# A change to a kernel

A Trainium2 kernel in raw Bass for eight cores. Each change is traced through the code before it is run; then its result is given, and at the end why.

## The inputs

From the reference program:

~~~python
D_MODEL = 1024
BATCH = 1
SEQ = 1024
DEPTH = 1
DN_HEADS = 8
DN_HEAD_DIM = 128
DN_WIDTH = DN_HEADS * DN_HEAD_DIM
DN_CONV = 4
DN_CHUNK = 64
SB_HEADS = 8
SB_HEAD_DIM = 128
SB_WIDTH = SB_HEADS * SB_HEAD_DIM
SB_BLOCK = 128
D_FF = 2816
FFN_CONV = 3
EPS = 1e-6
DN_QKV_END = 3 * DN_WIDTH
DN_A_END = DN_QKV_END + DN_HEADS
DN_B_END = DN_A_END + DN_HEADS
DN_G_END = DN_B_END + DN_WIDTH
SB_QKV_END = DN_G_END + 3 * SB_WIDTH
IN_WIDTH = SB_QKV_END + 2 * D_MODEL
SPLIT_IDX = (DN_QKV_END, DN_A_END, DN_B_END, DN_G_END, SB_QKV_END)
kernel_name = 'hybrid_gdn_stickbreak_convffn'
_drawn_inputs = setup_inputs
def setup_inputs(seed: int = 0) -> dict:
    key = jax.random.key(seed)
    ks = jax.random.split(key, 20)
    L = DEPTH
    nrm = lambda k, shape, fan_in: jax.random.normal(k, shape, jnp.float32) * (fan_in ** -0.5)
    gain = lambda k, shape: 1.0 + 0.02 * jax.random.normal(k, shape, jnp.float32)
    x = jax.random.normal(ks[0], (BATCH, SEQ, D_MODEL), jnp.float32)
    norm1_w = gain(ks[1], (L, D_MODEL))
    w_in = nrm(ks[2], (L, D_MODEL, IN_WIDTH), D_MODEL)
    dn_conv_w = nrm(ks[3], (L, DN_CONV, 3 * DN_WIDTH), DN_CONV)
    dn_A_log = jnp.log(jax.random.uniform(ks[4], (L, DN_HEADS), jnp.float32, 1.0, 16.0))
    dt = jnp.exp(jax.random.uniform(ks[5], (L, DN_HEADS), jnp.float32, np.log(1e-3), np.log(1e-1)))
    dn_dt_bias = dt + jnp.log(-jnp.expm1(-dt))
    dn_norm_w = gain(ks[6], (L, DN_HEAD_DIM))
    w_proj_dn = nrm(ks[7], (L, DN_WIDTH, D_MODEL), DN_WIDTH)
    w_proj_sb = nrm(ks[8], (L, SB_WIDTH, D_MODEL), SB_WIDTH)
    w_out = nrm(ks[9], (L, D_MODEL, D_MODEL), D_MODEL)
    norm2_w = gain(ks[10], (L, D_MODEL))
    ffn_w_up = nrm(ks[11], (L, D_MODEL, 2 * D_FF), D_MODEL)
    ffn_conv_w = nrm(ks[12], (L, FFN_CONV, 2 * D_FF), FFN_CONV)
    ffn_w_down = nrm(ks[13], (L, D_FF, D_MODEL), D_FF)
    norm_f_w = gain(ks[14], (D_MODEL,))
    return {'x': x, 'norm1_w': norm1_w, 'w_in': w_in, 'dn_conv_w': dn_conv_w,
            'dn_A_log': dn_A_log, 'dn_dt_bias': dn_dt_bias, 'dn_norm_w': dn_norm_w,
            'w_proj_dn': w_proj_dn, 'w_proj_sb': w_proj_sb, 'w_out': w_out,
            'norm2_w': norm2_w, 'ffn_w_up': ffn_w_up, 'ffn_conv_w': ffn_conv_w,
            'ffn_w_down': ffn_w_down, 'norm_f_w': norm_f_w}
def setup_inputs(seed=0):
    import zlib
    import numpy as np
    out = dict(_drawn_inputs(seed))
    spreads = {}
    factors = {'norm1_w': 3.724, 'dn_norm_w': 8.0, 'norm2_w': 12.62, 'norm_f_w': 8.264}
    for name, (base, spread) in spreads.items():
        noise = np.random.default_rng([zlib.crc32(name.encode()), seed]).standard_normal(out[name].shape)
        drawn = base * np.exp(spread * noise) if base else spread * noise
        out[name] = __import__('jax').numpy.asarray(drawn.astype(out[name].dtype))
    for name, factor in factors.items():
        out[name] = (out[name] * factor).astype(out[name].dtype)
    return out
~~~

## The kernel

This version passes the check below. Parts that the changes do not touch are left out, as marked.

~~~python
from contextlib import ExitStack
import numpy as np
import concourse.bass as bass
from concourse import mybir
P = 128
CORES = 8
F32 = mybir.dt.float32
F32R = mybir.dt.float32r
BF16 = mybir.dt.bfloat16
ALU = mybir.AluOpType
ACT = mybir.ActivationFunctionType
EPS = 1e-6
BIG = 1e30
HEADS = 8
HALF = 512
LEVELS = 7
FFN_TAPS = 3
DN_TAPS = 4
HALO = FFN_TAPS - 1
OWN = P + HALO
QOWN = OWN + DN_TAPS - 1
O0 = P - HALO
def numbered(names):
    return {name: i + 1 for i, name in enumerate(names)}
# ... lines 25 to 29 left out
DN_V, DN_K, SB_V, SB_K = range(4)
DN_Q, DN_G, SB_Q = range(3)
# ... lines 32 to 38 left out
PARTS = projection_parts()
# ... lines 40 to 42 left out
PART_SLOT = [t for t, parts in enumerate(PARTS_IN_SLOT) for _ in range(parts)]
HALF_DONE = {(u, half): t for (u, half, k), t in zip(PARTS, PART_SLOT) if k == 7}
OWN_DONE = {u: t for (u, half, k), t in zip(PARTS, PART_SLOT) if half is None}
CONV_START = {(u, half): HALF_DONE[u, half] + 1 for u in (DN_V, DN_K) for half in (0, 1)}
Q_CONV = max(OWN_DONE[DN_Q] + 1, CONV_START[DN_K, 1] + DN_TAPS)
def delta_steps():
# ... lines 49 to 52 left out
    for level in range(1, LEVELS):
        pe += [f"P{level}", f"X{level}", f"Y{level}"]
        act += [f"P{level}", f"K{level}"]
        dve += [f"X{level}", f"Y{level}"]
# ... lines 57 to 62 left out
    dve += ["no", "fo"]
    return numbered(pe), numbered(act), numbered(dve), numbered(pool)
D_PE, D_ACT, D_DVE, D_POOL = delta_steps()
SCANS = 4
A_PE = numbered(["v0", "v1", "z", "hz", "t1", "t0", "ht", "o"])
# ... lines 68 to 75 stand in the diff
    return h * len(table) + table[name]
def build(nc, x_t, norm1, w_frame, w_own, w_ab, conv, a_log, dt_bias, dn_norm, w_tail, norm2,
          ffn_conv, norm_f, out):
    KB, T = x_t.shape[1], x_t.shape[2]
    D = KB * P
    TB = T // P
    FB = ffn_conv.shape[1] // 2
    SCALE = float(P) ** -0.5
    OWN_FIRST = T - OWN
    HKEYS = T - P
# ... lines 86 to 90 left out
    DOWN_RING = 3
    DOWN_LAG = 2
    whole = ExitStack()
    with whole:
        def sem(name):
            return whole.enter_context(nc.semaphore(name))
        def sb(name, shape, dt=F32, ctx=whole):
            return ctx.enter_context(nc.sbuf_tensor(name, shape, dt))
        identf, ones = sb("identf", [P, P]), sb("ones", [P, P])
        identb = sb("identb", [P, P], BF16)
        eps, eps_q = sb("eps", [P, 1]), sb("eps_q", [P, 1])
        n1_own = sb("n1_own", [P, KB, QOWN])
        x_own = sb("x_own", [P, KB, OWN])
        rstd_rows = sb("rstd_rows", [P, T])
        o_dn, o_sb = sb("o_dn", [P, HEADS, OWN]), sb("o_sb", [P, HEADS, OWN])
        w_raw = [sb(f"w_raw{i}", [P, KB, P]) for i in (0, 1)]
        w_hi = [sb(f"w_hi{i}", [P, KB, P], F32R) for i in (0, 1)]
        w_lo = [sb(f"w_lo{i}", [P, KB, P], F32R) for i in (0, 1)]
        wo = [sb(f"wo{i}", [P, KB, P]) for i in range(OWN_RING)]
        scratch = sb("scratch", [P, KB, T])
        xs = [scratch[:, i, :] for i in range(KB)]
        X, Y, Y2, C0, C1, dec, vb, kd = xs
        Cs, Ys = [C0, C1], [Y, Y2]
        R = sb("R", [P, T // 2])
        ck, nk, nv, sig = (sb(n, [P, T]) for n in ("ck", "nk", "nv", "sig"))
        pre = sb("pre", [P, DN_TAPS - 1 + T])
        nsk, nsv = sb("nsk", [P, T]), sb("nsv", [P, T])
        sv = sb("sv", [P, TB, P])
        keep, beta = C1, X
        aT = sb("aT", [P, TB, OWN])
        hkeep, hbeta = C0[0:HALO, 0:HKEYS], Y2[0:HALO, 0:HKEYS]
        nq, eg = sb("nq", [P, 2 * P]), sb("eg", [P, 2 * P])
# ... lines 123 to 129 left out
        sums, logs, rows = sb("sums", [P, 2, TB]), sb("logs", [P, 2, TB]), sb("rows", [P, 3, TB])
        inv = sb("inv", [P, TB])
        G, BETA, NBEG, EGL, EGLAST = range(5)
        tab = sb("tab", [P, HEADS, 5, TB])
        cwt = sb("cwt", [P, HEADS, 3, DN_TAPS])
# ... lines 135 to 137 left out
        level_mask = sb("level_mask", [P, LEVELS, P], BF16)
        psum = whole.enter_context(nc.psum_tensor("psum", [P, 8, HALF], F32))
        gemm_bank = [psum[:, 0, :], psum[:, 1, :]]
        z_bank = psum[:, 2:4, :].rearrange("p b n -> p (b n)")
        z_pair = [psum[:, 2, :], psum[:, 3, :]]
# ... lines 143 to 149 stand in the diff
        gemm_halves, gemm_read = sem("gemm_halves"), sem("gemm_read")
        own_landed = [sem(f"own_landed{i}") for i in range(OWN_RING)]
        own_done, own_read = sem("own_done"), sem("own_read")
        conv_taps, q_taps = sem("conv_taps"), sem("q_taps")
        sigmoids, silus = sem("sigmoids"), sem("silus")
        delta_products, delta_act = sem("delta_products"), sem("delta_act")
        delta_vec, delta_pool = sem("delta_vec"), sem("delta_pool")
        attn_products, attn_act = sem("attn_products"), sem("attn_act")
        attn_vec, attn_pool = sem("attn_vec"), sem("attn_pool")
        gates_done, x_rstd = sem("gates_done"), sem("x_rstd")
        def chunk(n):
            return slice(n * P, (n + 1) * P)
        def halves(i):
            return slice(i * HALF, (i + 1) * HALF)
        def unit(h, u):
            return BIG_UNITS * h + u
        def own_unit(h, u):
            return OWN_UNITS * h + u
        def head_of(h, u):
            head = h - 1 if u == SB_K else h
            return head if 0 <= head < HEADS else None
        def load_unit(sp, U):
            if U >= 2:
                sp.wait_ge(hi_split, U - 1)
                sp.wait_ge(lo_split, U - 1)
            sp.dma_start(w_raw[U % 2][:, :, :], w_frame[U]).then_inc(raw_landed[U % 2], 16)
        def load_own(sp, O):
            if O >= OWN_RING:
                sp.wait_ge(own_done, O - OWN_RING + 1)
            sp.dma_start(wo[O % OWN_RING][:, :, :], w_own[O]).then_inc(own_landed[O % OWN_RING], 16)
# ... lines 180 to 191 stand in the diff
            made = []
            for u in range(BIG_UNITS):
                if head_of(h, u) is None:
                    continue
                U = unit(head_of(h, u), u) + 2
                if t == HALF_DONE[u, 1] + 1 and U < BIG_UNITS * HEADS:
                    made.append(U)
            return made
# ... lines 200 to 206 stand in the diff
                               start=(k == 0), stop=(k == KB - 1))
            if ks[-1] == KB - 1:
                mm.then_inc(own_done, 1)
        def first_tap(v, y, products, w, width, taps):
            v.scalar_tensor_tensor(out=y, in0=products, scalar=w[:, DN_TAPS - 1:DN_TAPS], in1=width,
                                   op0=ALU.mult, op1=ALU.mult).then_inc(taps, 1)
        def conv_tap(v, y, x, w, j, taps, value):
# ... lines 214 to 220 stand in the diff
                if half is None:
                    if u == DN_Q and h:
                        pe.wait_ge(attn_act, step(h - 1, A_ACT, "hbeta"))
# ... lines 224 to 244 stand in the diff
                if u in CONVOLVED and t == done + 5:
                    y, name, _ = CONVOLVED[u]
                    act.wait_ge(conv_taps, step(h, CONVS, f"{name}{half}3"))
                    if h or u == DN_K or half:
                        act.wait_ge(silus, silus_before(h, name, half))
                    act.activation(sig[:, halves(half)], y[:, halves(half)], ACT.Sigmoid).then_inc(sigmoids, 1)
            for u, done in OWN_DONE.items():
                O = own_unit(h, u)
                if u == DN_Q and t == Q_CONV + 4:
# ... lines 254 to 257 left out
                if u == DN_G and t == G_SIG:
                    act.wait_ge(own_read, O + 1)
                    act.wait_ge(silus, step(h, SILUS, "q"))
                    act.activation(sig_o[:, :], ng[h % 2][:, :], ACT.Sigmoid).then_inc(sigmoids, 1)
        G_SIG = max(OWN_DONE[DN_G] + 2, Q_CONV + 5)
# ... lines 263 to 266 left out
        def normed(v, dst, products, width, signal):
            v.tensor_tensor(dst, products, rstd_rows[:, T - width:T], ALU.mult).then_inc(signal, 1)
        def vec_project(v, h, t):
            for (u, half), done in HALF_DONE.items():
                head = head_of(h, u)
# ... lines 272 to 286 stand in the diff
                    dst = pre[:, DN_TAPS - 1 + half * HALF:DN_TAPS - 1 + (half + 1) * HALF]
                else:
# ... lines 289 to 295 stand in the diff
                    continue
                v.wait_ge(own_done, O + 1)
                if u == DN_Q:
                    first_tap(v, nq[:, O0:2 * P], own_bank(O, QOWN)[:, DN_TAPS - 1:QOWN], cwt[:, h, 0, :],
                              rstd_rows[:, T - OWN:T], q_taps)
                    if h:
                        v.wait_ge(q_taps, DN_TAPS * h)
                    normed(v, pre_q[:, :], own_bank(O, QOWN), QOWN, own_read)
# ... lines 304 to 309 left out
            for (u, half), first in CONV_START.items():
                y, name, row = CONVOLVED[u]
# ... lines 312 to 314 left out
                if j == 1:
                    v.wait_ge(gemm_read, 2 * unit(h, u) + half + 1)
# ... lines 317 to 320 left out
            if 1 <= j < DN_TAPS and h < HEADS:
                if j == 1:
                    v.wait_ge(own_read, own_unit(h, DN_Q) + 1)
# ... lines 324 to 359 left out
        def pe_delta(pe, h, t):
            def turn(i, bank, src):
                for q in range(4):
                    tr = pe.transpose(bank[:, chunk(q)], src[:, chunk(4 * i + q)], identf[:, :])
                tr.then_inc(delta_products, 1)
            def as_rows(bank, table, chunks):
                for q, n in enumerate(chunks):
                    tr = pe.transpose(bank[:, chunk(q)], table[:, n:n + 1].to_broadcast([P, P]), identf[:, :])
# ... lines 368 to 375 left out
            if t == 1:
# ... lines 377 to 380 left out
                for q in (0, 1):
                    tr = pe.transpose(dbank[0][:, chunk(q)], nq[:, chunk(q)], identf[:, :])
# ... lines 383 to 395 left out
            if t == 7:
                for i in (0, 1):
                    pe.wait_ge(delta_vec, step(h, D_DVE, f"D{i}"))
                    for q in range(4):
                        mm = pe.matmul(z_pair[i][:, chunk(q)], ck[:, chunk(4 * i + q)], ck[:, chunk(4 * i + q)],
                                       start=True, stop=True)
                    mm.then_inc(delta_products, 1)
            if t == 8:
                for n, cols in OWN_COLS.items():
                    mm = pe.matmul(dbank[0][:, 2 * P + cols.start:2 * P + cols.stop], ck[:, chunk(n)], nq[:, cols],
# ... lines 406 to 414 left out
            if part == 0:
# ... lines 416 to 420 left out
                for n in range(TB):
                    rows_, q = placed(n)
                    mm = pe.matmul(dbank[0][rows_, first(q)], Cs[level % 2][:, first(n)], y[:, second(n)], start=True, stop=True)
                mm.then_inc(delta_products, 1)
                for q in range(TB // 2):
                    tr = pe.transpose(dbank[1][:, chunk(q)], y[:, chunk(q)], identf[:, :])
                tr.then_inc(delta_products, 1)
            if part == 1:
                pe.wait_ge(delta_act, step(h, D_ACT, f"P{level}"))
                pe.wait_ge(delta_vec, step(h, D_DVE, f"X{level}"))
                for q in range(TB // 2):
                    mm = pe.matmul(dbank[1][:, chunk(q)], X[:, chunk(q)], R[:, chunk(q)], start=True, stop=True)
# ... lines 433 to 629 left out
        def pe_attn(pe, h, t):
            if t == V_SLOT:
                pe.wait_ge(gemm_read, 2 * unit(h, SB_V) + 2)
                pe.wait_ge(delta_vec, step(h, D_DVE, "L1"))
                for i in (0, 1):
                    for q in range(4):
                        tr = pe.transpose(z_pair[i][:, chunk(q)], nsv[:, chunk(4 * i + q)], identf[:, :])
                    tr.then_inc(attn_products, 1)
            if t == Z_SLOT:
# ... lines 639 to 643 left out
                pe.matmul(z_bank[:, T - P:T], identb[:, :], z_mask[:, :], start=False, stop=True,
                          skip_group_check=True).then_inc(attn_products, 1)
            if t == Z_SLOT + 4:
# ... lines 647 to 650 left out
                pe.matmul(z_bank[0:HALO, HKEYS - P:HKEYS], identb[:, O0:P], z_mask[:, :], start=False, stop=True,
                          skip_group_check=True).then_inc(attn_products, 1)
            for r, slot in SHARES_TURN.items():
                if t == slot:
                    pe.wait_ge(attn_pool, step(h, A_POOL, f"a{r}"))
                    for j in range(4 * r, 4 * r + 4):
                        tr = pe.transpose(side_bank[r][:, chunk(j % 4)], beta[:, chunk(j)], identf[:, :])
                    tr.then_inc(attn_products, 1)
            if t == HALO_SLOT + 8:
                pe.wait_ge(attn_pool, step(h, A_POOL, "ha"))
                pe.wait_ge(attn_act, step(h, A_ACT, "t0"))
                for j in range(HB):
                    tr = pe.transpose(t_bank[:, HALO * j:HALO * (j + 1)], hbeta[:, chunk(j)], identf[0:HALO, 0:HALO])
                tr.then_inc(attn_products, 1)
            if t == HALO_SLOT + 10:
                pe.wait_ge(attn_vec, step(h, A_DVE, "ht"))
                for j in range(TB):
                    mm = pe.matmul(ao_bank[:, 0:OWN], sv[:, j, :], aT[:, j, :], start=(j == 0), stop=(j == TB - 1))
# ... lines 669 to 693 left out
        def vec_attn(v, h, t):
            def scan(k, i, names):
# ... lines 696 to 701 left out
                v.tensor_tensor_scan(piece, piece, piece, k[:, first + w:first + w + 1] if i else 1.0,
                                     ALU.mult, ALU.bypass).then_inc(attn_vec, 1)
# ... lines 704 to 713 left out
        def pool_attn(pool, h, t):
            def shares(k, b, first, last):
                pool.tensor_tensor(b[:, first:last], b[:, first:last], k[:, first + 1:last + 1], ALU.mult).then_inc(attn_pool, 1)
            for r, done in ((1, SCANS // 2), (0, SCANS)):
                if t == Z_SLOT + done + 1 - r:
                    pool.wait_ge(attn_act, step(h, A_ACT, f"beta{r}"))
                    pool.wait_ge(attn_vec, step(h, A_DVE, f"scan{done - 1}"))
                    shares(keep, beta, r * HALF, min((r + 1) * HALF, T - 1))
# ... lines 722 to 725 left out
        LAST_SLOTS = HALF_DONE[SB_K, 1] + 2
        def first_slots(h):
            return LAST_SLOTS if h == HEADS - 1 else SLOTS
        frame_ctx = ExitStack()
        with frame_ctx:
# ... lines 731 to 760 stand in the diff
                    load_unit(sp, 0)
                    sp.dma_start(n1w, norm1).then_inc(c_norm, 16)
# ... lines 763 to 769 stand in the diff
                    sp.dma_start(al_b, a_log[0:1, :].to_broadcast([P, HEADS])).then_inc(c_small, 16)
                    sp.dma_start(dnw[:, :], dn_norm).then_inc(c_small, 16)
                    sp.dma_start(cwt[:, :, :, :], conv).then_inc(c_small, 16)
                    for u in range(OWN_UNITS):
                        load_own(sp, own_unit(0, u))
                    sp.dma_start(x_own[:, :, :], x_t[:, :, OWN_FIRST:T]).then_inc(x_own_in, 16)
                    for h in range(HEADS):
                        if h:
                            load_unit(sp, unit(h, DN_V))
                            load_unit(sp, unit(h, DN_K))
                            for u in range(OWN_UNITS):
                                load_own(sp, own_unit(h, u))
                        load_unit(sp, unit(h, SB_V))
                        load_unit(sp, unit(h, SB_K))
                    for g in range(OWN_RING):
                        load_own(sp, FIRST_GATE + g)
                    sp.wait_ge(x_own_in, 16)
                @block.gpsimd
                def _(pool):
# ... lines 789 to 792 left out
                        pool.wait_ge(masks, count[0])
                    g = nc.gpsimd
                    done(g.memset(ones[:, :], 1.0))
                    done(g.memset(eps[:, :], EPS))
                    done(g.memset(eps_q[:, :], EPS * P))
# ... lines 798 to 812 stand in the diff
                    done(g.memset(pos_mask[:, :], 0.0))
                    done(g.affine_select(out=pos_mask[:, :], in_=pos_mask[:, :], compare_op=ALU.is_gt,
                                         fill=BIG, base=0, pattern=[[-1, P]], channel_multiplier=1))
                    done(g.memset(neg_mask[:, :], 0.0))
                    done(g.affine_select(out=neg_mask[:, :], in_=neg_mask[:, :], compare_op=ALU.is_ge,
                                         fill=-BIG, base=0, pattern=[[1, P]], channel_multiplier=-1))
                    done(g.tensor_copy(identb[:, :], identf[:, :]))
# ... lines 820 to 833 left out
                    for h in range(-1, HEADS):
                        for t in range(first_slots(h)):
# ... lines 836 to 838 left out
                            if h < HEADS - 1:
                                pool_project(pool, h + 1, t)
                            for U in splits_at(h + 1, t):
                                split_lo(pool, U)
# ... lines 843 to 907 stand in the diff
                        for t in range(first_slots(h)):
                            pe_attn(pe, h, t)
                            pe_delta(pe, h, t)
                            pe_project(pe, h + 1, t, n1_hi, n1_lo)
                @block.scalar
                def _(act):
                    act.wait_ge(masks, 3)
                    def high_part(half, k):
                        act.wait_ge(x_landed[KB * half + k], 16)
# ... lines 917 to 947 stand in the diff
                        act.wait_ge(tab_dve, TAB_DVE["negabs"])
                        act.activation(t2, t1, ACT.Exp).then_inc(tab_act, 1)
                        act.activation(ea, al_b, ACT.Exp).then_inc(tab_act, 1)
                        act.wait_ge(tab_act, TAB_ACT["exp"])
                        act.activation(t3, t2, ACT.Ln, bias=ones[:, 0:1]).then_inc(tab_act, 1)
                    def decays():
                        act.wait_ge(tab_dve, TAB_DVE["left"])
                        act.activation(t2, tab[:, :, G, :], ACT.Exp).then_inc(tab_act, 1)
                        act.activation(tab[:, :, EGL, :], t1, ACT.Exp).then_inc(tab_act, 1)
                        act.activation(tab[:, :, EGLAST, :],
                                       sum_bank[:, 64:128].rearrange("p (h n) -> p h n", h=HEADS),
                                       ACT.Exp).then_inc(tab_act, 1)
                        act.activation(tab[:, :, BETA, :], ab[:, HEADS:, :], ACT.Sigmoid).then_inc(tab_act, 1)
# ... lines 961 to 968 left out
                    for h in range(HEADS):
                        for t in range(first_slots(h)):
# ... lines 971 to 974 left out
                            for U in splits_at(h + 1, t):
                                split_hi(act, U)
                @block.vector
                def _(v):
                    v.memset(nq[:, 0:O0], 0.0).then_inc(pads, 1)
                    v.memset(R[:, :], 0.0).then_inc(pads, 1)
                    v.memset(aT[:, TB - 1, 0:HALO], 0.0).then_inc(pads, 1)
                    def low_part(half, k):
                        v.wait_ge(n_hi, KB * half + k + 1)
# ... lines 984 to 1009 stand in the diff
                        v.wait_ge(tab_dve, TAB_DVE["y"])
                        v.tensor_scalar(t1, y_ab, -1.0, None, ALU.mult).then_inc(tab_dve, 1)
                        v.wait_ge(tab_dve, TAB_DVE["neg"])
                        v.tensor_tensor(t1, t1, y_ab, ALU.min).then_inc(tab_dve, 1)
                        v.wait_ge(tab_act, TAB_ACT["ln"])
                        v.scalar_tensor_tensor(out=y_ab, in0=y_ab, scalar=0.0, in1=t3, op0=ALU.max,
                                               op1=ALU.add).then_inc(tab_dve, 1)
                        v.wait_ge(tab_dve, TAB_DVE["softplus"])
                        v.scalar_tensor_tensor(out=gstep.rearrange("p (h n) -> p h n", h=HEADS), in0=y_ab, scalar=-1.0,
                                               in1=ea.unsqueeze(2).to_broadcast([P, HEADS, TB]), op0=ALU.mult,
                                               op1=ALU.mult).then_inc(tab_dve, 1)
                    def decay_sums():
                        v.wait_ge(ab_sum, 4)
                        v.tensor_copy(tab[:, :, G, :], sum_bank[:, 0:64].rearrange("p (h n) -> p h n", h=HEADS)).then_inc(tab_dve, 1)
                        v.wait_ge(tab_dve, TAB_DVE["G"])
# ... lines 1025 to 1041 stand in the diff
                            decay_sums()
                        if t == SUMS_SLOT + 2:
                            v.wait_ge(tab_act, TAB_ACT["beta"])
                            v.scalar_tensor_tensor(out=tab[:, :, NBEG, :], in0=tab[:, :, BETA, :], scalar=-1.0, in1=t2,
                                                   op0=ALU.mult, op1=ALU.mult).then_inc(tab_dve, 1)
# ... lines 1047 to 1052 left out
        with tail_ctx:
# ... lines 1054 to 1112 left out
            with nc.Block() as block:
# ... lines 1114 to 1152 left out
                def _(pe):
                    def tail_unit(q, src, ks=range(KB), r=None):
# ... lines 1155 to 1157 left out
                        for k in ks:
                            mm = pe.matmul(tail_bank(q)[:, 0:OWN], w[:, k, :], src[:, k, :], start=(k == 0), stop=(k == KB - 1))
                        if ks[-1] == KB - 1:
                            mm.then_inc(tail_units, 1)
                    def down(f):
                        terms = ((a_hi, d_hi, a_high, down_hi), (a_hi, d_lo, a_high, down_lo), (a_lo, d_hi, a_low, down_hi))
                        for j, (a, w, a_made, w_made) in enumerate(terms):
# ... lines 1165 to 1167 left out
                            for i in (0, 1):
                                mm = pe.matmul(dbank[i], a[f % DOWN_RING][:, :], columns[:, halves(i)], start=(f == 0 and j == 0),
# ... lines 1170 to 1197 left out
                    def sum_squares(i, width, bank):
                        pe.wait_ge(sq_done, i + 1)
                        pe.matmul(bank[:, 0:width], ones[:, :], sq2[i % 2][:, 0:width], start=(i % KB == 0),
                                  stop=(i % KB == KB - 1)).then_inc(sq_summed, 1)
# ... lines 1202 to 1311 left out
    tokens, width = x.shape
# ... lines 1313 to 1337 left out
    width, dn = HEADS * P, 3 * HEADS * P
    ab = dn + 2 * HEADS
# ... lines 1340 to 1366 left out
~~~

## The check

Each version is built for the chip and then run in the instruction-level simulator with its race detector on. The run must end, and the outputs must be finite and agree with the reference within bounds. A version can fail by a data race, a semaphore race, a deadlock, NaN or inf, wrong values, a read of memory that it has not written, or a refusal by the build. The simulator fills memory that was never written with NaN and refuses most reads of bytes that still belong to an earlier tile. The race detector takes semaphore waits and drains, with what follows from them, as order. Queue order serves between TensorE's matmuls and transposes, except in the row-tile case below; on another engine it does not order a compute instruction's write after an earlier compute instruction's read, whatever the distance. It also counts as data races, when nothing orders them, two engines on one PSUM bank and 32-partition quadrant, reads included; two matmuls from different row tiles of one tiling mode into one bank and quadrant; and two Pool instructions in which different Q7 cores both read or both write the same 16 partitions, the cores being counted from each operand's start partition. A wait on an engine's compute instruction covers its earlier compute instructions. Most reads of SBUF or PSUM bytes last written under another tensor's name are refused, padding included.

## Change 1, to the kernel above

~~~diff
--- before.py
+++ after.py
@@ -68,8 +68,8 @@
 A_ACT = numbered(["v0", "v1", "keep1", "keep0", "beta1", "beta0", "hkeep", "hbeta", "t1", "t0", "o"])
 A_DVE = numbered([f"scan{i}" for i in range(SCANS)] + [f"hscan{i}" for i in range(SCANS)] + ["ht"])
 A_POOL = numbered(["a1", "a0", "ha"])
-TAB_DVE = numbered(["wlow", "side", "ab", "y", "neg", "negabs", "softplus", "step", "G", "left", "nbeg"])
-TAB_ACT = numbered(["whigh", "exp", "ea", "ln", "eg", "egl", "eglast", "beta"])
+TAB_DVE = numbered(["wab", "ab", "y", "neg", "negabs", "softplus", "step", "G", "left", "nbeg"])
+TAB_ACT = numbered(["exp", "ea", "ln", "eg", "egl", "eglast", "beta"])
 SILUS = numbered(["v0", "v1", "k0", "k1", "q", "g"])
 CONVS = numbered([f"{name}{j}" for name in ("v0", "v1", "k0", "k1") for j in range(DN_TAPS)])
 def step(h, table, name):
@@ -143,7 +143,14 @@
         t_bank, ao_bank = psum[:, 4, :], psum[:, 5, :]
         side_bank = [t_bank, ao_bank]
         dbank = [psum[:, 6, :], psum[:, 7, :]]
+        FIRST_ORDER = [(0, 0), (1, 0), (0, 1), (1, 1)]
+        def frame_bank(U, half):
+            return z_pair[U] if U < 2 and half else gemm_bank[U if U < 2 else half]
+        def frames_done(U, half):
+            return FIRST_ORDER.index((U, half)) + 1 if U < 2 else 2 * U + half + 1
         def own_bank(O, width):
+            if O < 2:
+                return dbank[O][:, 0:width]
             return (z_pair if O < OWN_UNITS * HEADS else gemm_bank)[O % 2][:, 0:width]
         raw_landed = [sem(f"raw_landed{i}") for i in (0, 1)]
         hi_split, lo_split = sem("hi_split"), sem("lo_split")
@@ -180,12 +187,12 @@
         def split_hi(act, U):
             act.wait_ge(raw_landed[U % 2], 16 * (U // 2 + 1))
             if U >= 2:
-                act.wait_ge(gemm_halves, 2 * U - 2)
+                act.wait_ge(gemm_halves, frames_done(U - 2, 1))
             act.activation(w_hi[U % 2][:, :, :], w_raw[U % 2][:, :, :], ACT.Copy).then_inc(hi_split, 1)
         def split_lo(pool, U):
             pool.wait_ge(hi_split, U + 1)
             if U >= 2:
-                pool.wait_ge(gemm_halves, 2 * U - 2)
+                pool.wait_ge(gemm_halves, frames_done(U - 2, 1))
             pool.tensor_tensor(w_lo[U % 2][:, :, :], w_raw[U % 2][:, :, :],
                                w_hi[U % 2][:, :, :].bitcast(F32), ALU.subtract).then_inc(lo_split, 1)
         def splits_at(h, t):
@@ -200,7 +207,11 @@
         def own_products(pe, O, width, act_rows, ks=range(8)):
             if ks[0] == 0:
                 pe.wait_ge(own_landed[O % OWN_RING], 16 * (O // OWN_RING + 1))
-                if O >= 2:
+                if O < 2:
+                    pe.wait_ge(x_rstd, O + 1)
+                elif O == 2:
+                    pe.wait_ge(gemm_read, 2)
+                else:
                     pe.wait_ge(own_read, O - 1)
             for k in ks:
                 mm = pe.matmul(own_bank(O, width), wo[O % OWN_RING][:, k, :], act_rows[:, k, QOWN - width:QOWN],
@@ -214,7 +225,13 @@
             v.wait_ge(taps, value - 1)
             v.scalar_tensor_tensor(out=y, in0=x, scalar=w[:, DN_TAPS - 1 - j:DN_TAPS - j], in1=y,
                                    op0=ALU.mult, op1=ALU.add).then_inc(taps, 1)
-        def pe_project(pe, h, t, n1_hi, n1_lo, rows_wait=None, between=None):
+        def frame_part(pe, U, half, k, n1_hi, n1_lo):
+            for j, (w, a) in enumerate(((w_hi, n1_hi), (w_hi, n1_lo), (w_lo, n1_hi))):
+                mm = pe.matmul(frame_bank(U, half), w[U % 2][:, k, :], a[:, k, halves(half)],
+                               start=(k == 0 and j == 0), stop=(k == KB - 1 and j == 2))
+            if k == KB - 1:
+                mm.then_inc(gemm_halves, 1)
+        def pe_project(pe, h, t, n1_hi, n1_lo):
             for (u, half, k), slot in zip(PARTS, PART_SLOT):
                 if slot != t or head_of(h, u if half is not None else DN_V) is None:
                     continue
@@ -224,21 +241,14 @@
                     own_products(pe, own_unit(h, u), QOWN if u == DN_Q else OWN, n1_own)
                     continue
                 U = unit(head_of(h, u), u)
+                if U < 2:
+                    continue
                 if k == 0:
                     if half == 0:
                         pe.wait_ge(hi_split, U + 1)
                         pe.wait_ge(lo_split, U + 1)
-                    if U:
-                        pe.wait_ge(gemm_read, 2 * U + half - 1)
-                if rows_wait is not None and U == 0:
-                    rows_wait(pe, half, k)
-                for j, (w, a) in enumerate(((w_hi, n1_hi), (w_hi, n1_lo), (w_lo, n1_hi))):
-                    mm = pe.matmul(gemm_bank[half], w[U % 2][:, k, :], a[:, k, halves(half)],
-                                   start=(k == 0 and j == 0), stop=(k == KB - 1 and j == 2))
-                if k == KB - 1:
-                    mm.then_inc(gemm_halves, 1)
-                if between is not None:
-                    between(u, KB * half + k)
+                    pe.wait_ge(gemm_read, 2 * U + half - 1)
+                frame_part(pe, U, half, k, n1_hi, n1_lo)
         CONVOLVED = {DN_V: (nv, "v", 2), DN_K: (nk, "k", 1)}
         def act_project(act, h, t):
             for (u, half), done in HALF_DONE.items():
@@ -272,15 +282,15 @@
                 if t != done + 1 or head is None:
                     continue
                 U = unit(head, u)
-                v.wait_ge(gemm_halves, 2 * U + half + 1)
-                if U == 0:
+                v.wait_ge(gemm_halves, frames_done(U, half))
+                if U < 2:
                     v.wait_ge(x_rstd, half + 1)
                 if u in CONVOLVED:
                     y, name, row = CONVOLVED[u]
                     if h and half == 0:
                         v.wait_ge(*((delta_products, step(h - 1, D_PE, "v1")) if u == DN_V else
                                     (delta_act, step(h - 1, D_ACT, "ck"))))
-                    first_tap(v, y[:, halves(half)], gemm_bank[half], cwt[:, h, row, :], rstd_rows[:, halves(half)],
+                    first_tap(v, y[:, halves(half)], frame_bank(U, half), cwt[:, h, row, :], rstd_rows[:, halves(half)],
                               conv_taps)
                     if half == 0 and (h or u == DN_K):
                         v.wait_ge(conv_taps, step(h, CONVS, "v13") if u == DN_K else step(h - 1, CONVS, "k13"))
@@ -289,7 +299,7 @@
                     if head:
                         v.wait_ge(attn_products, step(head - 1, A_PE, "v1" if u == SB_V else "hz"))
                     dst = (nsv if u == SB_V else nsk)[:, halves(half)]
-                v.tensor_tensor(dst, gemm_bank[half], rstd_rows[:, halves(half)], ALU.mult).then_inc(gemm_read, 1)
+                v.tensor_tensor(dst, frame_bank(U, half), rstd_rows[:, halves(half)], ALU.mult).then_inc(gemm_read, 1)
             for u, done in OWN_DONE.items():
                 O = own_unit(h, u)
                 if t != done + 1 or h == HEADS:
@@ -731,30 +741,34 @@
             n1_hi = sb("n1_hi", [P, KB, T], F32R, frame_ctx)
             n1_lo = sb("n1_lo", [P, KB, T], F32R, frame_ctx)
             square_rows = [nk[:, :], nsk[:, :], nsv[:, :], sv[:, :, :].rearrange("p n c -> p (n c)")]
-            ab_rows = kd[0:4 * HEADS, :]
+            ab_rows = nsv[:, :]
             rstd = ck[:, 552:560]
             AB = 2 * HEADS
             wab = ck[:, 0:KB * AB].rearrange("p (k n) -> p k n", k=KB)
-            wab_parts = sb("wab_parts", [P, KB, 2 * AB], F32R, frame_ctx)
+            GROUP = 4
+            wab_normed = sb("wab_normed", [P, KB, 2 * AB], F32, frame_ctx)
+            std = ck[:, 544:552]
             dt_b, al_b = ck[:, 512:520], ck[:, 520:528]
             ea, n1w = ck[:, 528:536], ck[:, 536:544]
             y_ab, t1, t2, t3 = (nsk[:, 64 * i:64 * i + 64].rearrange("p (h n) -> p h n", h=HEADS) for i in range(4))
             gstep = nsk[:, 256:320]
             ab = nsk[:, 320:448].rearrange("p (c n) -> p c n", n=TB)
-            ab_bank, sum_bank = psum[:, 4, 0:TB * 2 * AB], psum[:, 5, 0:P]
-            SUMS_LAG, FACTORS_AFTER = 3, KB + 7
+            ab_bank, sum_bank = psum[:, 4:6, :].rearrange("p b n -> p (b n)"), psum[:, 5, 0:P]
             AB_TURN = HALF_DONE[DN_K, 1] + 2
             SUMS_SLOT = AB_TURN + 6
-            ab_sides = ab_bank.rearrange("p (n r c) -> p r c n", n=TB, r=2)
+            ab_groups = ab_bank.rearrange("p (n g c) -> p c n g", n=TB, g=4)
             c_norm, c_small, x_own_in, masks = sem("c_norm"), sem("c_small"), sem("x_own_in"), sem("masks")
             x_landed = [sem(f"x_landed{n}") for n in range(2 * KB)]
-            x_sq_act, x_sq_pool, x_ss = sem("x_sq_act"), sem("x_sq_pool"), sem("x_ss")
-            x_std, x_std_cols, x_inv = sem("x_std"), sem("x_std_cols"), sem("x_inv")
+            x_sq, x_sum, x_ss = sem("x_sq"), sem("x_sum"), sem("x_ss")
+            x_std, x_inv = sem("x_std"), sem("x_inv")
             x_rows, ab_read = sem("x_rows"), sem("ab_read")
+            GROUP_SUMS = KB - KB // GROUP
+            def sums_before(half, k):
+                return GROUP_SUMS * half + k - 1 - k // GROUP
             n_hi, n_lo, n_own = sem("n_hi"), sem("n_lo"), sem("n_own")
             ab_sum, tab_act, tab_dve, pads = sem("ab_sum"), sem("tab_act"), sem("tab_dve"), sem("pads")
             def squares(k):
-                return square_rows[k % 4][:, halves(k // 4)]
+                return square_rows[k // 2][:, halves(k % 2)]
             with nc.Block() as block:
                 @block.sync
                 def _(sp):
@@ -763,7 +777,7 @@
                     for half in (0, 1):
                         for k in range(KB):
                             sp.dma_start(xs[k][:, halves(half)], x_t[:, k, halves(half)]).then_inc(x_landed[KB * half + k], 16)
-                            if half == 1 and k == 1:
+                            if half == 0 and k == 3:
                                 load_unit(sp, 1)
                     sp.dma_start(wab, w_ab).then_inc(c_small, 16)
                     sp.dma_start(dt_b, dt_bias[0:1, :].to_broadcast([P, HEADS])).then_inc(c_small, 16)
@@ -798,15 +812,6 @@
                     done(g.memset(identf[:, :], 0.0))
                     done(g.affine_select(out=identf[:, :], in_=identf[:, :], compare_op=ALU.not_equal,
                                          fill=1.0, base=0, pattern=[[-1, P]], channel_multiplier=1))
-                    def row_squares(half):
-                        for k in range(1, KB, 2):
-                            pool.wait_ge(x_landed[KB * half + k], 16)
-                            if half:
-                                pool.wait_ge(x_ss, k + 1)
-                            pool.tensor_tensor(squares(k), xs[k][:, halves(half)], xs[k][:, halves(half)],
-                                               ALU.mult).then_inc(x_sq_pool, 1)
-                    row_squares(0)
-                    row_squares(1)
                     split_lo(pool, 1)
                     done(g.affine_select(out=tri[:, :], in_=ones[:, :], compare_op=ALU.is_ge,
                                          fill=0.0, base=0, pattern=[[1, P]], channel_multiplier=-1))
@@ -843,65 +848,55 @@
                 @block.tensor
                 def _(pe):
                     pe.wait_ge(masks, 5)
-                    def sum_squares(half, k):
-                        if k % 2:
-                            pe.wait_ge(x_sq_pool, KB // 2 * half + k // 2 + 1)
-                        else:
-                            pe.wait_ge(x_sq_act, KB // 2 * half + k // 2 + 1)
-                        pe.matmul(dbank[half], ones[:, :], squares(k), start=(k == 0), stop=(k == KB - 1)).then_inc(x_ss, 1)
-                    def std_columns(half):
-                        pe.wait_ge(x_std, half + 1)
+                    def sum_squares(half, g):
+                        pe.wait_ge(x_sum, sums_before(half, GROUP * (g + 1) - 1) + 1)
                         for n in range(4):
-                            tr = pe.transpose(z_pair[half][:, chunk(n)], rstd_rows[:, chunk(4 * half + n)], identf[:, :])
-                        tr.then_inc(x_std_cols, 1)
+                            mm = pe.matmul(dbank[half][:, 2 * n:2 * n + 2], squares(GROUP * g)[:, chunk(n)], ones[:, 0:2],
+                                           start=(g == 0 and n == 0), stop=(g == KB // GROUP - 1 and n == 3), skip_group_check=True)
+                        mm.then_inc(x_ss, 1)
                     def token_factors(half):
                         pe.wait_ge(x_inv, half + 1)
                         for n in range(4):
-                            tr = pe.transpose(z_pair[half][:, chunk(n)],
+                            tr = pe.transpose(dbank[half][:, chunk(n)],
                                               rstd[:, 4 * half + n:4 * half + n + 1].to_broadcast([P, P]), identf[:, :])
                         tr.then_inc(x_rows, 1)
-                    SUMS_AFTER = {i: [i - SUMS_LAG] for i in range(SUMS_LAG, 2 * KB + SUMS_LAG)}
-                    def between(u, i):
-                        if u == DN_V:
-                            j = i
-                        elif u == DN_K:
-                            j = i + 2 * KB
-                        else:
-                            return
-                        for n in SUMS_AFTER.get(j, []):
-                            sum_squares(n // KB, n % KB)
-                        for half in (0, 1):
-                            if j == KB * (half + 1) + SUMS_LAG + 2:
-                                std_columns(half)
-                            if j == KB * (half + 1) + SUMS_LAG + 4:
-                                token_factors(half)
-                        if u != DN_K:
-                            return
-                        if i == 0:
-                            pe.wait_ge(tab_dve, TAB_DVE["wlow"])
-                        half, k = i // KB, i % KB
-                        pe.matmul(side_bank[half][0:2 * AB, :], wab_parts[:, k, :], n1_hi[:, k, halves(half)],
-                                  start=(k == 0), stop=False)
-                        mm = pe.matmul(side_bank[half][0:AB, :], wab_parts[:, k, 0:AB], n1_lo[:, k, halves(half)],
-                                       start=False, stop=(k == KB - 1))
-                        if k == KB - 1:
-                            mm.then_inc(ab_sum, 1)
-                    def rows_wait(pe, half, k):
-                        pe.wait_ge(n_lo, KB * half + k + 1)
+                    def ab_products(half):
+                        if half == 0:
+                            pe.wait_ge(tab_dve, TAB_DVE["wab"])
+                        for i in range(KB // 4):
+                            for c in range(4):
+                                k = 4 * i + c
+                                mm = pe.matmul(side_bank[half][2 * AB * c:2 * AB * (c + 1), :], wab_normed[:, k, :], xs[k][:, halves(half)],
+                                               start=(i == 0), stop=(i == KB // 4 - 1))
+                        mm.then_inc(ab_sum, 1)
+                    SUMS_AFTER = {(1, 0, 2): (0, 0), (0, 1, 1): (0, 1), (1, 1, 1): (1, 0), (1, 1, 6): (1, 1)}
+                    FACTORS_AFTER = (0, 1, 7)
+                    for U, half in FIRST_ORDER:
+                        if half == 0:
+                            pe.wait_ge(hi_split, U + 1)
+                            pe.wait_ge(lo_split, U + 1)
+                        for k in range(KB):
+                            pe.wait_ge(n_lo, KB * half + k + 1)
+                            frame_part(pe, U, half, k, n1_hi, n1_lo)
+                            if (U, half, k) in SUMS_AFTER:
+                                sum_squares(*SUMS_AFTER[U, half, k])
+                            if (U, half, k) == FACTORS_AFTER:
+                                token_factors(0)
+                    for half in (0, 1):
+                        ab_products(half)
+                    token_factors(1)
+                    pe.wait_ge(n_own, 1)
                     for t in range(SLOTS):
-                        pe_project(pe, 0, t, n1_hi, n1_lo, rows_wait, between)
+                        pe_project(pe, 0, t, n1_hi, n1_lo)
                         if t == AB_TURN:
                             pe.wait_ge(ab_read, 2)
                             for n in range(TB):
-                                tr = pe.transpose(ab_bank[:, 2 * AB * n:2 * AB * (n + 1)], ab_rows[:, chunk(n)],
-                                                  identf[0:2 * AB, 0:2 * AB])
+                                tr = pe.transpose(ab_bank[:, chunk(n)], ab_rows[:, chunk(n)], identf[:, :])
                             tr.then_inc(ab_sum, 1)
                         if t == SUMS_SLOT:
                             pe.wait_ge(tab_dve, TAB_DVE["step"])
                             pe.matmul(sum_bank[:, 0:64], tri[:, :], gstep, start=True, stop=True)
                             pe.matmul(sum_bank[:, 64:128], ones[:, :], gstep, start=True, stop=True).then_inc(ab_sum, 1)
-                        if t == OWN_DONE[DN_Q] - 1:
-                            pe.wait_ge(n_own, 1)
                     pe.wait_ge(tab_dve, TAB_DVE["nbeg"])
                     pe.wait_ge(tab_act, TAB_ACT["beta"])
                     for h in range(HEADS):
@@ -917,31 +912,33 @@
                         act.activation(n1_hi[:, k, halves(half)], xs[k][:, halves(half)], ACT.Copy,
                                        scale=n1w[:, k:k + 1]).then_inc(n_hi, 1)
                     def row_squares(half, k):
-                        if half:
-                            act.wait_ge(x_ss, k + 1)
-                        act.activation(squares(k), xs[k][:, halves(half)], ACT.Square).then_inc(x_sq_act, 1)
+                        if half and k % GROUP:
+                            act.wait_ge(x_sum, sums_before(0, k) + 1)
+                        elif half:
+                            act.wait_ge(x_ss, k // GROUP + 1)
+                        act.activation(squares(k), xs[k][:, halves(half)], ACT.Square).then_inc(x_sq, 1)
                     def roots(half):
-                        act.wait_ge(x_ss, KB * half + KB)
-                        act.activation(rstd_rows[:, halves(half)], dbank[half], ACT.Sqrt,
+                        act.wait_ge(x_ss, 2 * half + 2)
+                        act.activation(std[:, 4 * half:4 * half + 4],
+                                       dbank[half][:, 0:8].rearrange("p (n c) -> p n c", c=2)[:, :, 0], ACT.Sqrt,
                                        bias=eps[:, :], scale=1.0 / D).then_inc(x_std, 1)
                     def factor_rows(half):
                         act.wait_ge(x_rows, half + 1)
-                        act.activation(rstd_rows[:, halves(half)], z_pair[half], ACT.Copy).then_inc(x_rstd, 1)
+                        act.activation(rstd_rows[:, halves(half)], dbank[half], ACT.Copy).then_inc(x_rstd, 1)
                     act.activation(inv[:, 0:1], eps[:, :], ACT.Copy)
                     split_hi(act, 0)
                     act.wait_ge(c_norm, 16)
-                    for half in (0, 1):
-                        for k in range(KB):
-                            high_part(half, k)
-                            if (half, k) == (1, 3):
-                                split_hi(act, 1)
-                            if k % 2 == 0:
-                                row_squares(half, k)
-                            if (half, k) == (1, 6):
-                                roots(0)
+                    SQUARES_LAG = 2
+                    for i in range(2 * KB + SQUARES_LAG):
+                        if i < 2 * KB:
+                            high_part(i // KB, i % KB)
+                        if i == 5:
+                            split_hi(act, 1)
+                        if i >= SQUARES_LAG:
+                            row_squares((i - SQUARES_LAG) // KB, (i - SQUARES_LAG) % KB)
+                        if i == KB + 6:
+                            roots(0)
                     factor_rows(0)
-                    act.wait_ge(c_small, 16 * 5)
-                    act.activation(wab_parts[:, :, 0:AB], wab, ACT.Copy).then_inc(tab_act, 1)
                     roots(1)
                     factor_rows(1)
                     def softplus():
@@ -984,26 +981,36 @@
                         v.scalar_tensor_tensor(out=n1_lo[:, k, halves(half)], in0=xs[k][:, halves(half)], scalar=n1w[:, k:k + 1],
                                                in1=n1_hi[:, k, halves(half)].bitcast(F32), op0=ALU.mult,
                                                op1=ALU.subtract).then_inc(n_lo, 1)
+                    def add_squares(half, k):
+                        v.wait_ge(x_sq, KB * half + k + 1)
+                        if k % GROUP > 1:
+                            v.wait_ge(x_sum, sums_before(half, k))
+                        total = squares(k - k % GROUP)
+                        v.tensor_tensor(total, total, squares(k), ALU.add).then_inc(x_sum, 1)
                     def factors(half):
-                        v.wait_ge(x_std_cols, half + 1)
-                        v.reciprocal(rstd[:, 4 * half:4 * half + 4],
-                                     z_pair[half].rearrange("p (n c) -> p n c", n=4)[:, :, 0]).then_inc(x_inv, 1)
+                        v.wait_ge(x_std, half + 1)
+                        v.reciprocal(rstd[:, 4 * half:4 * half + 4], std[:, 4 * half:4 * half + 4]).then_inc(x_inv, 1)
                     split_lo(v, 0)
                     v.wait_ge(c_norm, 16)
+                    ADDS_AFTER = {5: [1], 6: [2], 7: [3], 9: [5], 10: [6], 11: [7], 13: [KB + 1], 14: [KB + 2],
+                                  15: [KB + 3, KB + 5, KB + 6, KB + 7]}
                     for i in range(2 * KB):
                         low_part(i // KB, i % KB)
-                        if i == FACTORS_AFTER:
+                        for n in ADDS_AFTER.get(i, []):
+                            add_squares(n // KB, n % KB)
+                        if i == KB + 6:
                             factors(0)
-                    v.wait_ge(tab_act, TAB_ACT["whigh"])
-                    v.tensor_tensor(wab_parts[:, :, AB:2 * AB], wab, wab_parts[:, :, 0:AB].bitcast(F32),
-                                    ALU.subtract).then_inc(tab_dve, 1)
+                    v.tensor_tensor(n1_own[:, :, :], scratch[:, :, T - QOWN:T],
+                                    n1w.unsqueeze(2).to_broadcast([P, KB, QOWN]), ALU.mult).then_inc(n_own, 1)
+                    v.memset(wab_normed[:, :, AB:2 * AB], 0.0)
+                    v.wait_ge(c_small, 16 * 5)
+                    v.tensor_tensor(wab_normed[:, :, 0:AB], wab, n1w.unsqueeze(2).to_broadcast([P, KB, AB]),
+                                    ALU.mult).then_inc(tab_dve, 1)
                     v.memset(pre[:, 0:DN_TAPS - 1], 0.0).then_inc(pads, 1)
                     v.wait_ge(c_small, 16 * 5)
                     def decay_steps():
                         v.wait_ge(ab_sum, 3)
-                        v.tensor_copy(ab, ab_sides[:, 0]).then_inc(tab_dve, 1)
-                        v.wait_ge(tab_dve, TAB_DVE["side"])
-                        v.tensor_tensor(ab, ab, ab_sides[:, 1], ALU.add).then_inc(tab_dve, 1)
+                        v.tensor_reduce(ab, ab_groups[:, 0:AB], mybir.AxisListType.X, ALU.add).then_inc(tab_dve, 1)
                         v.wait_ge(tab_dve, TAB_DVE["ab"])
                         v.tensor_tensor(y_ab, ab[:, 0:HEADS, :], dt_b.unsqueeze(2).to_broadcast([P, HEADS, TB]),
                                         ALU.add).then_inc(tab_dve, 1)
@@ -1025,17 +1032,14 @@
                         v.tensor_tensor(t1, sum_bank[:, 64:128].rearrange("p (h n) -> p h n", h=HEADS),
                                         tab[:, :, G, :], ALU.subtract).then_inc(tab_dve, 1)
                     for t in range(SLOTS):
-                        for half in (0, 1):
-                            if t == HALF_DONE[DN_K, half] + 1:
-                                v.wait_ge(ab_sum, half + 1)
-                                v.tensor_tensor(ab_rows[:, halves(half)], side_bank[half][0:2 * AB, :],
-                                                rstd_rows[0:2 * AB, halves(half)], ALU.mult).then_inc(ab_read, 1)
                         vec_project(v, 0, t)
                         if t == HALF_DONE[DN_V, 0] + 1:
                             factors(1)
-                        if t == HALF_DONE[DN_V, 1] + 1:
-                            v.tensor_tensor(n1_own[:, :, :], scratch[:, :, T - QOWN:T],
-                                            n1w.unsqueeze(2).to_broadcast([P, KB, QOWN]), ALU.mult).then_inc(n_own, 1)
+                        if t == HALF_DONE[DN_K, 0] + 1:
+                            for half in (0, 1):
+                                v.wait_ge(ab_sum, half + 1)
+                                v.tensor_tensor(ab_rows[:, halves(half)], side_bank[half], rstd_rows[:, halves(half)],
+                                                ALU.mult).then_inc(ab_read, 1)
                         if t == AB_TURN + 1:
                             decay_steps()
                         if t == SUMS_SLOT + 1:
~~~

### Trace

1. Hunks in order, contents only:
 - The TAB tables shrink to 10 and 7 names.
 - `FIRST_ORDER`, `frame_bank` and `frames_done` are new. `own_bank` uses dbank for O<2.
 - `split_hi`/`split_lo` wait through `frames_done`.
 - `own_products` has new waits on x_rstd and gemm_read.
 - `frame_part` is split out, and `pe_project` skips U<2.
 - `vec_project` takes banks and counts from the helpers.
 - Setup: `ab_rows` becomes nsv; `wab_normed`, `std`, `ab_groups`, x_sq and x_sum are new; squares are remapped.
 - SP loads unit 1 earlier.
 - Pool loses `row_squares`, leaving `split_lo(pool, 1)` directly after identf.
 - PE gets new sums, factors, ab products and an explicit first loop.
 - ScalarE makes all squares. VectorE adds them, makes n1_own earlier, makes wab_normed, and reduces ab.

2. Tables. TAB_DVE is wab 1, ab 2, up to nbeg 10; TAB_ACT is exp 1, ea 2, ln 3, up to beta 7. Removed incs: whigh, wlow, side. New incs: wab once; `tensor_reduce` gives ab. The counts agree.

3. Frame banks. (0,0) uses bank 0, (1,0) bank 1, (0,1) z_pair[0], (1,1) z_pair[1]. `frames_done` gives 1, 2, 3, 4. Unit 2 half 0 waits gemm_read 3 and reuses bank 0, whose reader is gemm_read 1. Half 1 waits 4 for bank 1, whose reader is 3. Closed. Own unit 0 waits x_rstd 1 and own unit 1 waits x_rstd 2, which cover ScalarE's reads of dbank. O=2 waits gemm_read 2, the reader of z_pair[0]. Closed.

4. Squares. `sums_before(0,k)` is 0,1,2 for k=1,2,3 and 3,4,5 for k=5,6,7; half 1 adds 6. Can half 1 overwrite squares still in use? k=0 waits x_ss 1 and k=4 waits x_ss 2, which are PE's reads of the totals. k=1 waits x_sum 1 and k=7 waits x_sum 6, the adds that read them. The in-place add for k=2 waits x_sum 1. PE waits 3, 6, 9, 12. Each is exactly the needed count.

5. Sum matmuls. Each output is [128,2] at columns 2n. Only g=0, n=0 carries start, which clears the bank's bits; n=1..3 then overwrite and g=1 adds. The Trainium skill's PSUM page gives this as the working idiom for groups in disjoint columns. `roots` reads columns 0,2,4,6 and gets four std columns. `token_factors` overwrites dbank only after x_inv, which follows x_std. Closed.

6. Could the first loop deadlock? ScalarE i=10 needs x_ss 1, from PE after (1,0,2), which needs hi_split 2 (ScalarE i=5), lo_split 2 and n_lo 8. ScalarE i=14 needs x_ss 2, from PE after (0,1,1), which needs n_lo 10 and x_sum 6 (VectorE i=11, x_sq 8 from ScalarE i=9). `factors(0)` at VectorE i=14 needs x_std 1, from ScalarE i=14. PE's `token_factors(0)` follows k=7 of (0,1), n_lo 16, reached at VectorE i=15. x_sum 9 and 12 are also made at i=15. There is no cycle.

7. ab products. For c=0..3 the output is partitions 32c..32c+31 with start at i=0, so each quadrant is its own group; K is 128, so no row tiles differ. The zero half of wab_normed is written by the memset, earlier on VectorE than the awaited inc. After the transposes column 128n+32g+c holds one group; `ab_groups[:, 0:16]` is [P,16,8,4], and reducing the last axis gives [P,16,8], the shape of `ab`. Closed. nsv as ab_rows is read at AB_TURN, before the SB_V write if that half ends later; the slot table is left out.

8. nk holds squares(0) and is also the DN_K destination. VectorE writes it after `factors(1)`, which waits x_std 2, hence x_ss 4. Closed.

9. The removed Pool block. The old sequence was `row_squares(0)`, `row_squares(1)` with `pool.wait_ge(x_ss, k + 1)` for k=1,3,5,7, then `split_lo(pool, 1)`. Now Pool makes ones, eps, eps_q and identf and goes straight to `pool.wait_ge(hi_split, U + 1)`, value 2, then `.then_inc(lo_split, 1)`. The other early incrementer is VectorE: `split_lo(v, 0)` waits hi_split 1 and increments the same lo_split. Is VectorE's increment ordered before Pool's?

10. Chain behind hi_split 2: ScalarE does `split_hi(act, 0)`, waits c_norm, runs `high_part` 0 to 5 (waits x_landed only) and `row_squares(0,0..2)` (half 0, no wait), then `split_hi(act, 1)`, which waits raw_landed[1]. SP issues unit 1's load with no wait. Nothing there waits on lo_split, n_lo or x_sum. Pool's own masks waits are on Pool's memsets and its affine_select. So the lo_split increments of VectorE and Pool are unordered.

11. Who waits between 0 and 2? PE: `pe.wait_ge(lo_split, U + 1)` with U=0, value 1, met by either. If Pool's comes first, PE can read w_lo[0] while VectorE writes it. SP: `sp.wait_ge(lo_split, U - 1)` for U=2, value 1; Pool's increment would release the DMA into w_raw[0] while VectorE may still read it. Previously x_ss could rise only after PE had passed lo_split 1, which put Pool's increment behind VectorE's. Does another wait cover it now? PE's n_lo 1 comes from VectorE after its split, so it protects PE's data for w_lo[0], but not the ambiguity of the lo_split wait. The SP wait has no such cover.

12. Weighing: values, banks, counts and the new chain hold up on the printed lines. The fault is lo_split: two engines increment it unordered, and waits at 1 can be met by either. It holds by structure, whatever the timing, and it stands early in the run. The w_raw[0] overwrite is a possible data race resting on the same ambiguous wait, so it ranks behind. The forecast is a semaphore race on lo_split.

Verdict before the run: it fails with a semaphore race (chance of passing: 10 in 100).

### Result

The version failed with a semaphore race.

~~~text
SemaphoreRace: Pool (I-234) increments semaphore 103:lo_split from 1 to 2 and is not ordered after PE (I-647)'s wait for it >= 1, which can be met by DVE (I-5844) (incremented it to 1) and also by this update: on hardware the wait may pass after either.
~~~

## Trying a fix

Steps 9 to 11 found this fault: DVE's `split_lo(v, 0)` and Pool's `split_lo(pool, 1)` are the two unordered increments of 103:lo_split, and PE waits for 1. A Pool wait for 1 before its split orders the increments for both PE and SP.

~~~diff
--- before.py
+++ after.py
@@ -813,4 +813,5 @@
                     done(g.affine_select(out=identf[:, :], in_=identf[:, :], compare_op=ALU.not_equal,
                                          fill=1.0, base=0, pattern=[[-1, P]], channel_multiplier=1))
+                    pool.wait_ge(lo_split, 1)
                     split_lo(pool, 1)
                     done(g.affine_select(out=tri[:, :], in_=ones[:, :], compare_op=ALU.is_ge,
~~~

Pool's increment now follows the only one that can make lo_split 1, so neither wait for 1 is ambiguous. No count changes. The wait cannot close a cycle: `split_lo(v, 0)` stands before VectorE's other printed waits and needs only unit 0's high part. The remaining risk is a fault that this one hid, such as `ab_rows` in nsv against the SB_V write, whose slots are left out. Chance of passing: 80 in 100.

The patched version passed the check.

The run confirms that Pool's wait for VectorE's increment removes the report and that no second fault shows; the patched version was not run on a chip. The patch cures the fault. It gives up the overlap of Pool's split of unit 1 with VectorE's split of unit 0. Moving unit 0's low split to Pool is another candidate, which was not run. The forecast's risk in nsv was a guess at left-out slots.

## Why change 1 failed

The deciding rule is that an increment which a wait did not count, but which could help meet it in place of one that it counted, is safe only when it is ordered after that wait, or after the increments that the wait counted. It comes from the check, and the message applies it. Before the change, Pool's `pool.wait_ge(x_ss, k + 1)` in half 1 supplied that order through PE.

On a chip, Pool's increment landing first would free SP's wait for 1, so unit 2's load could overwrite `w_raw[0]` while VectorE still reads it. PE's data has cover from `n_lo`, which VectorE increments after its split. The code permits the SP overwrite; whether the timing ever reaches it is not run.

The trace in hindsight. Steps 9 to 11 decided it: the deleted Pool wait, the chain behind `hi_split` 2, and PE's wait for 1 that either engine can meet. The result confirms that pair.

Step 6 holds on a recount: `roots(0)` runs at ScalarE i=14, the wait for part `(0, 1, 7)` is n_lo 16, and x_sum 7 and 8 come at VectorE i=13 and 14, so the four adds at i=15 make 9 to 12.

Step 11 says that PE can read `w_lo[0]` while VectorE writes it. That is false as stated, and the same step takes it back: PE's wait for n_lo 1 stands before its first read and covers VectorE's earlier split.

Step 7's nsv timing rested on left-out lines; the patched version keeps those lines, and its run reports no race there.

To carry over. When a change removes waits from one engine's stream, list every semaphore that engine later increments together with another engine, and check for each wait on it that every increment it does not count, but which could help meet it in place of one that it counts, is still ordered after that wait or after the increments that it counts.
